# A change to a kernel

A Trainium2 kernel in raw Bass. Each change is traced through the code before it is run; then its result is given, and at the end why.

## The inputs

From the reference program:

~~~python
D_MODEL = 1024
BATCH = 1
SEQ = 256
DEPTH = 2
HEAD_DIM = 64
MIX_WIDTH = D_MODEL
FOX_HEADS = MIX_WIDTH // (4 * HEAD_DIM)
MOBA_HEADS = MIX_WIDTH // (4 * HEAD_DIM)
RWKV_HEADS = MIX_WIDTH // (2 * HEAD_DIM)
FOX_WIDTH = FOX_HEADS * HEAD_DIM
MOBA_WIDTH = MOBA_HEADS * HEAD_DIM
RWKV_WIDTH = RWKV_HEADS * HEAD_DIM
RWKV_DECAY_LORA = 64
RWKV_ICLR_LORA = 64
RWKV_GATE_LORA = 160
RWKV_GN_EPS = 64e-5
FOX_IN = 3 * FOX_WIDTH + FOX_HEADS
MOBA_IN = 3 * MOBA_WIDTH
RWKV_IN = 3 * RWKV_WIDTH + RWKV_DECAY_LORA + RWKV_ICLR_LORA + RWKV_GATE_LORA
IN_WIDTH = FOX_IN + MOBA_IN + RWKV_IN
FOX_QBLOCK = 128
MOBA_BLOCK = 256
MOBA_TOPK = 3
MOBA_QCHUNK = 32
ROPE_THETA = 500000.0
ROPE_DIM = HEAD_DIM // 4
FFN_DIM = 2816
MEM_LEN = 256
XATTN_HEADS = 4
XATTN_HEAD_DIM = 128
XATTN_WIDTH = XATTN_HEADS * XATTN_HEAD_DIM
NORM_EPS = 1e-6
CONV_WIDTH = 512
CONV_KSIZE = 3
ATTN_HEADS = 8
ATTN_WIDTH = ATTN_HEADS * HEAD_DIM
IDX_HEADS = 8
IDX_DIM = 64
INDEX_TOPK = 256
Q_BLOCK = 128
def setup_inputs(seed=0):
    out = dict(first_inputs(seed))
    for name, value in second_inputs(seed + 1).items():
        if name != "x":
            out[name + "_2"] = value
    return out
def setup_inputs(seed=0):
    import zlib
    import numpy as np
    out = dict(_drawn_inputs(seed))
    spreads = {}
    factors = {'ffn1_norm': 2.978,
     'fox_q_gain': 8.0,
     'fox_k_gain': 8.0,
     'moba_q_gain': 8.0,
     'moba_k_gain': 8.0,
     'rwkv_k_k': 4.614,
     'rwkv_ln_w': 4.202,
     'rwkv_ln_b': 3.519,
     'xattn_norm': 8.0,
     'xattn_mem_norm': 8.0,
     'xattn_q_gain': 8.0,
     'xattn_k_gain': 8.0,
     'ffn2_norm': 3.615,
     'q_norm_g_2': 29.268,
     'k_norm_g_2': 32.713,
     'norm_g_2': 2.811,
     'pool_scale_2': 8.0}
    for name, (base, spread) in spreads.items():
        noise = np.random.default_rng([zlib.crc32(name.encode()), seed]).standard_normal(out[name].shape)
        drawn = base * np.exp(spread * noise) if base else spread * noise
        out[name] = __import__('jax').numpy.asarray(drawn.astype(out[name].dtype))
    for name, factor in factors.items():
        out[name] = (out[name] * factor).astype(out[name].dtype)
    return out
~~~

## The kernel

This version passes the check below. Parts that the changes do not touch are left out, as marked.

~~~python
import numpy as np
import concourse.bass as bass
from concourse import mybir
F32 = mybir.dt.float32
F32R = mybir.dt.float32r
BF16 = mybir.dt.bfloat16
I32 = mybir.dt.int32
ACT = mybir.ActivationFunctionType
ALU = mybir.AluOpType
AX = mybir.AxisListType.X
P = 128
S = 256
NT = S // P
# ... lines 14 to 19 left out
HD = 64
# ... lines 21 to 34 left out
PV_MUL, PV_MUK, PV_MUR, PV_MUV, PV_KA, PV_KK, PV_RK, PV_A0, PV_N = 42, 45, 49, 53, 57, 61, 65, 69, 73
# ... lines 36 to 82 left out
class Signal:
    def __init__(self, nc, name, values, known):
        self.sem, self.n, self.values, self.known = nc.alloc_semaphore(name), 0, values, known
    def mark(self, ins, *what):
        self.n += 1
        if self.known:
            assert self.values[what] == self.n, what
        else:
            assert what not in self.values, what
            self.values[what] = self.n
        ins.then_inc(self.sem, 1)
    def __call__(self, *what):
        return self.sem, self.values[what] if self.known else 1
    def last(self):
        return self.sem, self.n
# ... lines 98 to 103 left out
class Program:
    def __init__(self, nc, a, values, known):
# ... lines 106 to 114 left out
        self.rw_pe, self.rw_act, self.rw_dve, self.rw_pool = s["rw_pe"], s["rw_act"], s["rw_dve"], s["rw_pool"]
# ... lines 116 to 135 left out
        self.X = sb("x_res", [P, NT, D], F32)
# ... lines 137 to 144 left out
        self.PS = nc.alloc_psum_tensor("ps", [P, 8 * 512], F32)
        self.places1()
        self.places2()
    def bank(self, b, n=512, nb=1):
        return self.PS[:, b * 512:b * 512 + (n if nb == 1 else nb * 512)]
# ... lines 150 to 152 left out
    def mem(self, *shape):
        n = int(np.prod(shape))
        v = self.arena[:, self.top:self.top + n]
        self.top += n
        assert self.top <= self.arena_n, (self.top, self.arena_n)
        if len(shape) == 1:
            return v
        names = "abcd"[:len(shape)]
        return v.rearrange(f"p ({' '.join(names)}) -> p {' '.join(names)}", **dict(zip(names, shape)))
    def places1(self):
        self.top = 0
        self.XN, hsg = self.mem(NT, D), self.mem(2, NT, 256)
        self.H, self.SG = hsg[:, 0], hsg[:, 1]
# ... lines 166 to 175 stand in the diff
        self.LM = self.BK.rearrange("p a h k -> p (a h k)")[:, 0:3 * S].rearrange("p (i k) -> p i k", i=3)
        self.ZR = self.E2
        self.MK = self.mem(NT, 8, 4, HD)
        t2 = self.mem(2048)
        self.T2 = [t2[:, 1024 * t:1024 * (t + 1)].rearrange("p (a h c) -> p a h c", a=2, h=8) for t in range(NT)]
        self.XG = [xn[:, 1024 + 512 * t:1536 + 512 * t].rearrange("p (h c) -> p h c", h=8) for t in range(NT)]
        flat = lambda x: x.rearrange("p h k -> p (h k)")
        by_token = lambda x: flat(x).rearrange("p (t c) -> p t c", t=NT)
        self.VAL, self.BWE, self.KWE, self.Y, self.G = (self.SGW, by_token(self.AT),
                                                        self.EX.rearrange("p c x -> p (c x)")[:, 0:1024].rearrange(
                                                            "p (t c) -> p t c", t=NT),
                                                        by_token(self.KT), by_token(self.RT))
        self.RHS, self.U = flat(self.E2)[:, 0:512], flat(self.E2)[:, 512:1024]
        self.ST, self.STW = (flat(self.E3)[:, i * 512:(i + 1) * 512].rearrange("p (h c) -> p h c", h=4)
                             for i in range(2))
        lora = flat(self.LORA)
        self.P2, self.GN = lora[:, 0:1024].rearrange("p (t c) -> p t c", t=NT), lora[:, 1024:1536]
        sm = self.SM
        self.CS = sm[:, 128:160].rearrange("p (t a d) -> p t a d", t=NT, a=2)
# ... lines 195 to 201 stand in the diff
        self.mQK = turned.rearrange("p (h k) -> p h k", h=4)
        self.aQT = {True: self.mem(2, S), False: self.mQK[:, 0:2, :]}
        self.aKT = {True: self.mem(2, S), False: self.mQK[:, 2:4, :]}
        mk = self.MK.rearrange("p t h a c -> p (t h a c)")
        four = lambda x: x.rearrange("p (h k) -> p h k", h=4)
# ... lines 207 to 213 left out
        self.MEM = self.mem(8, S)
        both = self.MEM.rearrange("p k s -> p (k s)")
        self.rows_of_mem = self.BK.rearrange("p a h k -> p (a h k)").rearrange("p (t d) -> p t d", t=NT)
# ... lines 217 to 220 left out
        self.xQT, self.xSQ = self.mem(4, S), self.mem(4, S)
        self.xP = [self.mem(2, S) for i in range(4)]
        self.xPT = [self.mem(4 * P) for i in range(4)]
        self.xrq, self.xmx, self.xsm, self.xev = sm[:, 0:8], sm[:, 8:16], sm[:, 32:40], sm[:, 40:42]
        assert self.top <= end - 3072
    def places2(self):
        self.top = 0
        xn = self.mem(NT, D).rearrange("p a b -> p (a b)")
        self.slot = {n: self.mem(NT, 512) for n in SLOTS}
        self.ikw = self.mem(NT, 72)
        self.mg = [[self.mem(NT, 512) for h in range(2)] for branch in range(3)]
        self.rows2, self.PW, self.pv2 = self.mem(Q_N), self.mem(4, P), self.mem(PW_N)
        self.band = self.mem(4, BAND + P)
        self.sQT, self.sKT = (xn[:, i * 1024:(i + 1) * 1024].rearrange("p (h k) -> p h k", h=4) for i in range(2))
        self.sIQT, self.sIKT = self.mem(4, S), self.mem(S)
        flat = lambda n: self.slot[n].rearrange("p t c -> p (t c)")
        by4 = lambda n: flat(n).rearrange("p (k s) -> p k s", k=4)
        self.sSB = [flat("iq").rearrange("p (h k) -> p h k", h=8), self.mem(8, S)]
        self.sPT = [flat("k"), self.mem(16 * P)]
        self.sSQ = [self.sPT[1][:, i * 1024:(i + 1) * 1024].rearrange("p (t c) -> p t c", t=NT) for i in range(2)]
        self.turns = self.mem(3 * 512)
        self.score, self.M2 = ([self.mem(P * (t + 1)) for t in range(NT)] for i in range(2))
        self.SC, self.IK2 = self.SM[:, 128:384], self.SM[:, 256:512]
        self.ZT, self.BG, self.CV, self.POT = (by4(n) for n in ("cx", "cg", "cc", "ag"))
    def sp_program(self):
        sp = self.nc.sync
        turned = self.a["x_turned"].rearrange("p (k s) -> p k s", k=8)
        for u in range(RING):
            unit = self.a["stream"][u].rearrange("p (k n) -> p k n", k=2)
            sp.dma_start(self.XT[:, 2 * u:2 * u + 2, :], turned[:, 2 * u:2 * u + 2, :]).then_inc(self.s_turned[u], 16)
# ... lines 251 to 371 left out
    def pe_turn(self, key, cols, banks, ready, kt0=0):
        pe = self.nc.tensor
        for k, src in enumerate(cols):
            pe.wait_ge(*ready[k * len(ready) // len(cols)])
# ... lines 376 to 476 left out
        key, banks, last = (f, l), self.TURN_BANKS[f], NJ - 1
# ... lines 478 to 509 left out
        self.pe_ffn_out(last, 1, midway=(l, f, 1))
# ... lines 511 to 633 left out
    def act_cols(self, blk, l, g, unit, dst, col, bank, width=512, func=ACT.Copy):
# ... lines 635 to 638 left out
    def act_cols1(self, blk, l, g, unit, dst, col, bank, width=512, func=ACT.Copy):
# ... lines 640 to 643 left out
    def dve_cols(self, blk, l, g, unit, dst, col, bank, width=512):
# ... lines 645 to 648 left out
    def dve_head_norm(self, key, x, nh, hd, tmp, sm, m, gain=None):
# ... lines 650 to 653 left out
        m.mark(dve.tensor_reduce(sm, tmp.rearrange("p (h d) -> p h d", h=nh), AX, ALU.add), key, "sum")
        dve.wait_ge(*m.last())
        m.mark(dve.tensor_scalar(sm, sm, 1.0 / hd, EPS, ALU.mult, ALU.add), key, "mean")
    def dve_head_scale(self, key, x, nh, hd, sm, m, pooled, gain=None):
# ... lines 658 to 664 left out
    def pool_power(self, key, x, m, mean):
        pool = self.nc.gpsimd
        pool.wait_ge(*mean)
# ... lines 668 to 746 left out
    def act_mix_squares(self, l):
        act = self.nc.scalar
        for h in range(2):
            cols = slice(h * 512, (h + 1) * 512)
# ... lines 751 to 754 left out
    def dve_mix_scale(self, l):
# ... lines 756 to 758 left out
        dve.wait_ge(*self.mean_square(("mix", l), "sum"))
# ... lines 760 to 768 left out
    def act_mix_spread(self, l):
        act = self.nc.scalar
        act.wait_ge(*self.rw_pe("rms", l))
# ... lines 772 to 783 left out
    def pv(self, at, i, w=P):
        return self.PV[0:w, at + i:at + i + 1]
# ... lines 786 to 836 left out
    def pe_rw_lora(self, l):
# ... lines 838 to 845 left out
        for i in range(4):
            ins = pe.matmul(self.half((6, 7), i), W[0:64, 2, i * P:(i + 1) * P], self.LM[0:64, 2, :], start=True, stop=True,
                            skip_group_check=True)
# ... lines 849 to 853 left out
    def act_rw_lora(self, l):
        act, m = self.nc.scalar, self.rw_act
        for t in range(NT):
            act.wait_ge(*self.rw_pe("w", l, t))
            m.mark(act.activation(self.SGW[:, t, :], self.bank(4 + t), ACT.Sigmoid), "w", l, t)
        act.wait_ge(*self.rw_pe("a", l))
        for i in range(4):
            m.mark(act.activation(self.AT[:, i, :], self.half((6, 7), i), ACT.Sigmoid, bias=self.pv(PV_A0, i)), "a", l, i)
        act.wait_ge(*self.rw_pe("forget", l))
        m.mark(act.activation(self.Z[:, :, ZF:ZF + 4], self.bank(1)[:, S:S + 8].rearrange("p (t h) -> p t h", t=NT),
                              ACT.Copy), "forget", l)
    def pe_rw_cum(self, l, t):
        pe = self.nc.tensor
        pe.wait_ge(*(self.rw_act("a", l, 3) if t else self.rw_act("w", l, 1)))
        for i in range(4):
            ins = pe.matmul(self.bank(4 + 2 * t)[:, i * P:(i + 1) * P], self.SGW[:, t, i * P:(i + 1) * P],
                            self.c("cums"), start=True, stop=True, skip_group_check=True)
        self.rw_pe.mark(ins, "cum", l, t)
    def act_rw_decay(self, l, t):
        act, m = self.nc.scalar, self.rw_act
        src = self.bank(4 + 2 * t).rearrange("p (h c x) -> p h c x", h=4, c=2)
        chunks = lambda x: x.rearrange("p (h c) x -> p h c x", h=4)[:, :, 2 * t:2 * t + 2, :]
        by_chunk = self.E2.rearrange("p h (c x) -> p (h c) x", c=4)
        act.wait_ge(*self.rw_pe("cum", l, t))
        m.mark(act.activation(chunks(self.E1), src, ACT.Exp), "exp cum", l, t)
        m.mark(act.activation(chunks(by_chunk), src, ACT.Exp, scale=-1.0), "exp -cum", l, t)
# ... lines 880 to 888 left out
    def act_rw_keys(self, l):
        act, m = self.nc.scalar, self.rw_act
        for i in range(4):
            act.wait_ge(*self.rw_dve("mixed", "k", l, i))
            m.mark(act.activation(self.SQ[:, i, :], self.KT[:, i, :], ACT.Square, scale=self.pv(PV_KK, i)), "square", l, i)
    def act_rw_rates(self, l):
        act, m = self.nc.scalar, self.rw_act
        for i in range(4):
            m.mark(act.activation(self.KA[:, i, :], self.AT[:, i, :], ACT.Identity, scale=self.pv(PV_KA, i),
                                  bias=self.pv(PV_OMA, i)), "rate", l, i)
    def pe_rw_length(self, l):
        pe = self.nc.tensor
        pe.wait_ge(*self.rw_act("square", l, 3))
        for i in range(4):
            ins = pe.matmul(self.half((0, 1), i), self.c("head"), self.SQ[:, i, :], start=True, stop=True,
                            skip_group_check=True)
            if i % 2:
                self.rw_pe.mark(ins, "square sum", l, i // 2)
    def dve_rw_length(self, l):
        dve = self.nc.vector
        dve.wait_ge(*self.rw_pe("square sum", l, 1))
        for hp in range(2):
            self.rw_dve.mark(dve.tensor_scalar(self.SQ[:, 2 * hp:2 * hp + 2, :],
                                               self.bank(hp).rearrange("p (h k) -> p h k", h=2), 1e-24, None, ALU.max),
                             "square sum", l, hp)
    def act_rw_length(self, l):
        act, m = self.nc.scalar, self.rw_act
        act.wait_ge(*self.rw_dve("square sum", l, 1))
        m.mark(act.activation(self.SQ, self.SQ, ACT.Ln), "length log", l)
        act.wait_ge(*m("length log", l))
        for hp in range(2):
            m.mark(act.activation(self.SQ[:, 2 * hp:2 * hp + 2, :], self.SQ[:, 2 * hp:2 * hp + 2, :], ACT.Exp, scale=-0.5),
                   "length", l, hp)
    def dve_rw_rates(self, l):
# ... lines 923 to 925 left out
        m.mark(dve.tensor_tensor(self.BK[:, 1], self.KA, self.E2, ALU.mult), "rate e", l)
        m.mark(dve.tensor_tensor(self.AT, self.AT, self.E2, ALU.mult), "a e", l)
    def dve_rw_keys_k(self, l):
        dve, m = self.nc.vector, self.rw_dve
        dve.wait_ge(*m("rate e", l))
        dve.wait_ge(*m("mixed", "k", l, 3))
# ... lines 932 to 950 stand in the diff
        dve.wait_ge(*m("k w", l))
        dve.wait_ge(*self.rw_act("square", l, 3))
        m.mark(dve.tensor_tensor(self.KT, self.KT, self.KA, ALU.mult), "k", l)
    def dve_rw_queries(self, l):
        dve, m = self.nc.vector, self.rw_dve
# ... lines 956 to 962 stand in the diff
        for i in range(4):
            self.rw_act.mark(act.activation(self.RT[:, i, :], self.RT[:, i, :], ACT.Copy, scale=self.pv(PV_RK, i)),
                             "r k", l, i)
    def dve_rw_bonus(self, l):
        dve, m = self.nc.vector, self.rw_dve
        dve.wait_ge(*self.rw_act("r k", l, 3))
        dve.wait_ge(*m("k", l))
        m.mark(dve.tensor_tensor(self.RT, self.RT, self.KT, ALU.mult), "bonus", l)
    def dve_rw_end(self, l, part):
        dve, m = self.nc.vector, self.rw_dve
        wc = self.wc.unsqueeze(3).to_broadcast([P, 4, 4, HD])
        c4 = lambda x: x.rearrange("p h (c x) -> p h c x", c=4)
        dve.wait_ge(*self.rw_act("whole", l))
        if part == 0:
            dve.wait_ge(*m("a w", l))
            m.mark(dve.tensor_tensor(c4(self.E3), c4(self.BK[:, 0]), wc, ALU.mult), "b end", l)
        else:
            dve.wait_ge(*m("k w", l))
            m.mark(dve.tensor_tensor(c4(self.E2), c4(self.BK[:, 1]), wc, ALU.mult), "k end", l)
    def pe_rw_by_token(self, l, name, src, banks, need):
# ... lines 983 to 985 left out
        for t in range(NT):
            for i in range(4):
                ins = pe.transpose(self.bank(banks[t])[:, i * P:(i + 1) * P], src[:, i, t * P:(t + 1) * P], self.c("ident"))
            self.rw_pe.mark(ins, "by token", name, l, t)
    def act_rw_by_token(self, l, name, dst, banks):
        act = self.nc.scalar
        for t in range(NT):
            act.wait_ge(*self.rw_pe("by token", name, l, t))
            self.rw_act.mark(act.activation(dst[:, t, :], self.bank(banks[t]), ACT.Copy), "by token", name, l, t)
    def pe_rw_products(self, l, t, part):
        pe, m = self.nc.tensor, self.rw_pe
# ... lines 997 to 1001 left out
        for pair in range(part[0] // 2, part[-1] // 2 + 1):
            if t:
                for n in (2 * pair, 2 * pair + 1):
                    pe.wait_ge(*self.rw_dve("masked", l, 0, n))
            for i in range(2):
                for a in range(2):
                    for c in range(2):
                        cols = slice(t * P + c * HD, t * P + (c + 1) * HD)
                        for odd in range(2):
                            po = HD * odd
# ... lines 1012 to 1018 stand in the diff
        dve = self.nc.vector
        mask = self.c("mask4").unsqueeze(1).to_broadcast([P, 2, 256])
        for n in part:
            h0 = (0, 1, 4, 5)[n]
            dve.wait_ge(*self.rw_pe("products", l, t, n // 2))
            self.rw_dve.mark(dve.tensor_tensor(self.MK[:, t, h0:h0 + 3:2].rearrange("p h a c -> p h (a c)"),
# ... lines 1025 to 1028 left out
    def where(self, n):
        return self.c(n).bitcast(I32).unsqueeze(1).to_broadcast([P, 8, HD])
    def pool_rw_eye(self, l):
        pool = self.nc.gpsimd
        pool.wait_ge(*self.rw_dve("scaled", "v", l))
        eye = self.c("ident64").unsqueeze(1).to_broadcast([P, 8, HD])
        for t in range(NT):
            self.rw_pool.mark(pool.tensor_copy(self.T2[t][:, 0], eye), "eye", l, t)
    def dve_rw_inv0(self, l, t):
        dve, m, T = self.nc.vector, self.rw_dve, self.T2[t].rearrange("p a h c -> p a (h c)")
        low = self.c("lowT0").bitcast(I32).unsqueeze(1).to_broadcast([P, 4, HD])
        dve.wait_ge(*self.rw_pool("eye", l, t))
        dve.wait_ge(*m("masked", l, t, 3))
        for g in range(2):
            m.mark(dve.copy_predicated(self.T2[t][:, 0, 4 * g:4 * g + 4], low, self.MK[:, t, g::2, 0, :]), "TIT 0", l, t, g)
        dve.wait_ge(*m("TIT 0", l, t, 1))
        m.mark(dve.transpose(T[:, 1], T[:, 0]), "T", l, t, 0)
    def pe_rw_level(self, l, lv):
        pe, m = self.nc.tensor, self.rw_pe
        for t in range(NT):
            pe.wait_ge(*self.rw_dve("T", l, t, lv - 1))
            if lv == 1:
                pe.wait_ge(*self.rw_dve("masked", l, 1, 2 * t))
            for h in range(8):
                for c in range(2):
                    co = slice(c * HD, (c + 1) * HD)
                    ins = pe.matmul(self.x8(t)[co, h, :], self.MK[co, t, 2 * (h % 4) + h // 4, 0, :], self.T2[t][co, 1, h, :],
                                    start=True, stop=True, skip_group_check=True)
            m.mark(ins, "level x", l, t, lv)
        for t in range(NT):
            T, X = self.T2[t], self.XG[t]
# ... lines 1060 to 1062 left out
            for h in range(8):
                for c in range(2):
                    co = slice(c * HD, (c + 1) * HD)
                    pair = (T[co, 0, h, :], X[co, h, :]) if lv < 5 else (X[co, h, :], T[co, 0, h, :])
                    ins = pe.matmul(self.x8(t)[co, h, :], *pair, start=True, stop=True, skip_group_check=True)
            m.mark(ins, "level", l, t, lv)
    def act_rw_level(self, l, lv):
        act = self.nc.scalar
        for t in range(NT):
            act.wait_ge(*self.rw_pe("level x", l, t, lv))
            self.rw_act.mark(act.activation(self.XG[t], self.x8(t), ACT.Copy), "X", l, t, lv)
    def dve_rw_level(self, l, lv):
        dve, m = self.nc.vector, self.rw_dve
        for t in range(NT):
            T = self.T2[t].rearrange("p a h c -> p a (h c)")
            dve.wait_ge(*self.rw_pe("level", l, t, lv))
            m.mark(dve.copy_predicated(self.T2[t][:, int(lv < 5)], self.where(f"low{lv}" if lv < 5 else "up5"), self.x8(t)),
                   "T", l, t, lv)
            if lv < 5:
                dve.wait_ge(*m("T", l, t, lv))
                m.mark(dve.transpose(T[:, 0], T[:, 1]), "turned", l, t, lv)
    def rw_before(self, l, t, c):
        return self.rw_dve("state", l, t, c - 1) if c else self.rw_dve("state", l, t - 1, 1)
    def pool_rw_clear(self, l):
        pool = self.nc.gpsimd
# ... lines 1088 to 1141 stand in the diff
        for h in range(8):
            hc = slice(h * HD, (h + 1) * HD)
            if t == 0 and c:
# ... lines 1145 to 1157 stand in the diff
        self.rw_act.mark(act.activation(self.U[co, :], self.bank(5)[co, :], ACT.Copy), "u", l, t, c)
    def pool_rw_chunk(self, l, t, c):
        pool = self.nc.gpsimd
        if t or c:
            pool.wait_ge(*self.rw_before(l, t, c))
            wc = self.wc[:, :, 2 * t + c].unsqueeze(2).to_broadcast([P, 4, P])
            self.rw_pool.mark(pool.tensor_tensor(self.STW, self.ST, wc, ALU.mult), "decayed", l, t, c)
    def dve_rw_chunk(self, l, t, c):
# ... lines 1166 to 1169 left out
        dve.wait_ge(*self.rw_pe("state", l, t, c))
        ps = self.bank(6, 256).rearrange("p (h d) -> p h d", h=4)
        for g in range(2):
            po = slice(HD * g, HD * (g + 1))
            new = self.ST[po, :, HD * g:HD * (g + 1)]
            if t or c:
                ins = dve.tensor_tensor(new, self.STW[po, :, HD * g:HD * (g + 1)], ps[po], ALU.add)
            else:
                ins = dve.tensor_copy(new, ps[po])
        m.mark(ins, "state", l, t, c)
    def pe_rw_bonus(self, l, b):
        pe = self.nc.tensor
        pe.wait_ge(*self.at_dve(("moba", l, 1), "out"))
        pe.wait_ge(*self.rw_dve("bonus", l))
        for t in range(NT):
            for i in range(4):
                o = 8 * t + 2 * i
                ins = pe.matmul(self.bank(b)[:, o:o + 2], self.RT[:, i, t * P:(t + 1) * P], self.c("ones64"), start=True,
                                stop=True, skip_group_check=True)
        self.rw_pe.mark(ins, "bonus", l)
    def act_rw_bonus_out(self, l, b):
        act = self.nc.scalar
        act.wait_ge(*self.rw_pe("bonus", l))
        self.rw_act.mark(act.activation(self.bonus2, self.bank(b, 16), ACT.Copy), "bonus", l)
    def pe_rw_gate(self, l, t, b):
        pe, W, ts = self.nc.tensor, self.LORA, slice(t * P, (t + 1) * P)
        pe.wait_ge(*self.rw_act("low in", l, 2))
        pe.matmul(self.bank(b), self.LT1[:, ts], W[:, 1, :], start=True, stop=False)
        self.rw_pe.mark(pe.matmul(self.bank(b), self.LT0[64:96, ts], W[64:96, 2, :], start=False, stop=True), "gate", l, t)
    def act_rw_gate(self, l, t, b):
        act = self.nc.scalar
        act.wait_ge(*self.rw_pe("gate", l, t))
        self.rw_act.mark(act.activation(self.G[:, t, :], self.bank(b), ACT.Copy), "gate", l, t)
    def pool_rw_out(self, l, t):
        pool, m = self.nc.gpsimd, self.rw_pool
        x, g = self.P2[:, t, :], self.G[:, t, :]
        h3 = lambda x: x.rearrange("p (h d) -> p h d", h=8)
        pool.wait_ge(self.d_rows, 16 * (l + 1))
        pool.wait_ge(*self.rw_act("bonus", l))
        pool.wait_ge(*self.rw_act("by token", "v", l, t))
        pool.wait_ge(*self.rw_pe("gate", l, 1))
        m.mark(pool.tensor_tensor(h3(x), h3(self.VAL[:, t, :]), self.bonus[t].unsqueeze(2).to_broadcast([P, 8, HD]),
                                  ALU.mult), "out 0", l, t)
        pool.wait_ge(*m.last())
        m.mark(pool.tensor_tensor(x, x, self.rows[:, R_LB:R_LB + 512], ALU.add), "out 1", l, t)
        pool.wait_ge(*m.last())
# ... lines 1216 to 1231 stand in the diff
        m.mark(dve.tensor_reduce(ss, self.GN.rearrange("p (h d) -> p h d", h=8), AX, ALU.add), "gn squares", l, t)
        dve.wait_ge(*m.last())
        m.mark(dve.tensor_scalar(ss, ss, 1.0 / HD, GN_EPS, ALU.mult, ALU.add), "gn var", l, t)
        Y = self.Y[:, t, :]
        dve.wait_ge(*self.rw_pool("out 3", l, t))
        m.mark(dve.tensor_tensor(Y, Y, self.G[:, t, :], ALU.mult), "gn 0", l, t)
    def dve_rw_norm(self, l, t):
        dve, m, Y, ss = self.nc.vector, self.rw_dve, self.Y[:, t, :], self.var[t]
        y3 = Y.rearrange("p (h d) -> p h d", h=8)
        dve.wait_ge(*self.rw_pool(("gn rstd", l, t)))
        dve.wait_ge(*m("gn 0", l, t))
        m.mark(dve.tensor_tensor(y3, y3, ss.unsqueeze(2).to_broadcast([P, 8, HD]), ALU.mult), "gn 1", l, t)
        dve.wait_ge(*m.last())
# ... lines 1245 to 1251 stand in the diff
    def pool_rw_norm(self, l, t):
        self.pool_power(("gn rstd", l, t), self.var[t], self.rw_pool, self.rw_dve("gn var", l, t))
    def aq(self, fox):
        return 0 if fox else 256
    def at_columns(self, q):
# ... lines 1257 to 1259 left out
    def act_at_squares(self, l, q):
# ... lines 1261 to 1263 left out
        if not q:
            act.wait_ge(*self.at_dve("sum", l, True))
        self.at_act.mark(act.activation(self.asq.rearrange("p (t c) -> p t c", t=NT), self.at_columns(q), ACT.Square),
                         "squares", l, q)
    def dve_at_norm(self, l, q):
        dve, m, sm = self.nc.vector, self.at_dve, self.at_lengths(q)
        dve.wait_ge(*self.at_act("squares", l, q))
        m.mark(dve.tensor_reduce(sm, self.asq.rearrange("p (h d) -> p h d", d=HD), AX, ALU.add), "sum", l, q)
        dve.wait_ge(*m.last())
        m.mark(dve.tensor_scalar(sm, sm, 1.0 / HD, EPS, ALU.mult, ALU.add), "mean", l, q)
    def pool_at_norm(self, l, q):
        self.pool_power(("length", l, q), self.at_lengths(q), self.at_pool, self.at_dve("mean", l, q))
    def dve_at_scale(self, l, q):
        dve, m, x = self.nc.vector, self.at_dve, self.at_columns(q)
        x4 = x.rearrange("p t (h d) -> p t h d", d=HD)
        sm = self.at_lengths(q).rearrange("p (t h) -> p t h", t=NT)
        gain = R_GQ if q else R_GK
        dve.wait_ge(*self.at_pool(("length", l, q)))
        m.mark(dve.tensor_tensor(x4, x4, sm.unsqueeze(3).to_broadcast([P, NT, 8, HD]), ALU.mult), "scaled", l, q)
        dve.wait_ge(*m.last())
        dve.wait_ge(self.d_rows, 16 * (l + 1))
        m.mark(dve.tensor_tensor(x, x, self.rows[:, gain:gain + 512].unsqueeze(1).to_broadcast([P, NT, 512]), ALU.mult),
               "gained", l, q)
    def dve_at_rope(self, l, q):
# ... lines 1288 to 1291 left out
        cb, sb = (self.CS[:, :, i, :].unsqueeze(2).to_broadcast([P, NT, 4, 8]) for i in range(2))
# ... lines 1293 to 1300 left out
        dve.tensor_tensor(x1, x1, v[:, 0], ALU.subtract)
        m.mark(dve.tensor_tensor(x2, v[:, 2], v[:, 1], ALU.add), "roped", l, q)
# ... lines 1303 to 1357 left out
        m.mark(act.activation(ab, ab, ACT.Exp, scale=-1.0), "exp", l)
        act.wait_ge(*m.last())
        m.mark(act.activation(ab, ab, ACT.Ln, bias=1.0), "log", l)
# ... lines 1361 to 1391 left out
    def pe_at_logs(self, l):
# ... lines 1393 to 1395 left out
        for st in range(NT):
            for h in range(4):
                po, o = HD * (h % 2), h // 2 * S
                ins = pe.matmul(self.bank(7)[po:po + HD, o + st * P:o + S], self.LN[:, st, h:h + 1].to_broadcast([P, HD]),
                                self.c("cum")[:, st * S + st * P:(st + 1) * S], start=st == 0 and h < 2, stop=st == 1,
                                skip_group_check=True)
# ... lines 1402 to 1406 left out
    def pe_at_scores(self, l, fox, qt):
# ... lines 1408 to 1420 left out
        for h in range(4):
            hp, po = h // 2, HD * (h % 2)
            ins = pe.matmul(outs[h], self.aQT[fox][po:po + HD, hp, qs], self.aKT[fox][po:po + HD, hp, 0:nk], start=hp == 0,
                            stop=not fox, skip_group_check=True)
        for h in range(4 if fox else 0):
            r = HD * (h % 2)
            ins = pe.matmul(outs[h], self.c("cum")[r:r + 1, P:S], self.CR[r:r + 1, h // 2, 0:nk], start=False, stop=True,
                            skip_group_check=True)
# ... lines 1429 to 1458 left out
        before = {(True, 0): self.rw_act("exp -cum", l, 1), (True, 1): self.at_dve(("fox", l, 0), "out"),
                  (False, 0): self.at_dve(("moba", l, 0), "masked", 1)}
# ... lines 1461 to 1490 left out
    def dve_mem(self, l, part):
        dve, (hi, lo), (k, n) = self.nc.vector, self.mem_place(part), self.MEM_PARTS[part]
        dve.wait_ge(*self.turned_hi(("mem", l), part))
        self.turned_lo.mark(dve.tensor_tensor(lo, self.MEM[:, k:k + n, :], hi.bitcast(F32), ALU.subtract),
                            ("mem", l), part)
    def pe_kv(self, l, part, u):
        pe, n, b = self.nc.tensor, u, 2 if part else 0
        pe.wait_ge(*self.turned_lo(("mem", l), min(n, 2)))
# ... lines 1499 to 1505 left out
    def act_kv(self, l, part):
        act, m, b = self.nc.scalar, self.kv_act, 2 if part else 0
        if part == 0:
            act.wait_ge(*self.rstd(("mem", 0)))
# ... lines 1510 to 1513 left out
    def dve_kv_norm(self, l, part):
        dve, x, sm, m = self.nc.vector, self.kK.rearrange("p t c -> p (t c)"), self.SM[:, 400:408], self.kv_dve
# ... lines 1516 to 1564 left out
    def pe_xa_values(self, l, i):
# ... lines 1566 to 1570 left out
        for n in range(2):
            h = 2 * hp + n
            for k in range(NT):
                ins = pe.matmul(self.bank(hp)[:, n * S + t * P:n * S + (t + 1) * P], self.kV[:, k, h * P:(h + 1) * P],
                                self.xPT[i][:, (2 * n + k) * P:(2 * n + k + 1) * P], start=k == 0, stop=k == NT - 1,
                                skip_group_check=True)
        self.xa_pe.mark(ins, "values", l, i)
    def pe_xo(self, l, h, half, between=None):
# ... lines 1579 to 1667 left out
    def dve_xa_whole(self, l, i):
        dve, sm = self.nc.vector, self.xsm[:, 2 * i:2 * i + 2]
        dve.wait_ge(*self.xa_act("exp", l, i, 1))
        self.xa_dve.mark(dve.reciprocal(sm, sm), "whole", l, i)
    def pool_xa_probs(self, l, i):
        pool, sm = self.nc.gpsimd, self.xsm[:, 2 * i:2 * i + 2]
# ... lines 1674 to 1776 left out
    def pe_mix(self, l):
# ... lines 1778 to 1783 left out
        queries, keys, values = (self.pe_z(l, g) for g in (1, 2, 3))
        next(queries)
        next(queries)
        self.pe_rw_lora(l)
        next(queries)
        next(queries)
# ... lines 1790 to 1816 left out
        pe.wait_ge(*self.rw_dve("square sum", l, 1))
# ... lines 1818 to 1839 left out
        self.pe_rw_by_token(l, "b", self.E3, (5, 7), [self.rw_act("by token", "v", l, 1), self.rw_dve("b end", l)])
        self.pe_rw_level(l, 3)
        self.pe_rw_by_token(l, "k", self.E2, (5, 7), [self.rw_act("by token", "b", l, 1), self.rw_dve("k end", l)])
        self.pe_rw_level(l, 4)
        self.pe_rw_bonus(l, 3)
        self.pe_rw_gate(l, 0, 2)
# ... lines 1846 to 1852 stand in the diff
        self.pe_rw_state(l, 0, 0)
        self.pe_kv(l, 1, 0)
        self.pe_rw_rhs(l, 0, 1)
        self.pe_rw_early(l, 0, 1)
        self.pe_rw_u(l, 0, 1)
# ... lines 1858 to 1860 left out
        self.pe_rw_rhs(l, 1, 0)
        self.pe_rw_early(l, 1, 0)
        self.pe_rw_u(l, 1, 0)
        self.pe_kv(l, 1, 3)
        self.pe_rw_state(l, 1, 0)
# ... lines 1866 to 1872 stand in the diff
        self.pe_rw_state(l, 1, 1)
        for h in range(2):
            self.pe_wo_a(l, h, 0)
            self.pe_wo_a(l, h, 1)
        self.pe_turn(("wo_b", l), [[self.Y[:, t, k * P:(k + 1) * P] for t in range(NT)] for k in range(4)], (4, 5, 6, 7),
# ... lines 1878 to 1882 left out
    def act_mix(self, l):
# ... lines 1884 to 1920 left out
        self.act_rw_mix(l, "k", self.KT, PV_OMK)
# ... lines 1922 to 1930 left out
        self.act_rw_mix(l, "r", self.RT, PV_OMR)
# ... lines 1932 to 1982 left out
    def dve_mix(self, l):
# ... lines 1984 to 2019 left out
        self.dve_rw_mix(l, "k", self.KT, PV_MUK)
# ... lines 2021 to 2033 left out
        self.dve_rw_mix(l, "r", self.RT, PV_MUR)
# ... lines 2035 to 2064 left out
        self.dve_rw_bonus(l)
        self.dve_split(1)
        self.dve_rw_level(l, 4)
        self.dve_rw_level(l, 5)
        self.dve_split(1)
        self.dve_rw_chunk(l, 0, 0)
# ... lines 2071 to 2087 stand in the diff
        self.dve_split(1)
        self.dve_turn(("wo_b", l), 4, (4, 5, 6, 7), kt0=4)
        self.dve_split(3)
        for h in range(2):
            self.dve_add_half(l, "mix", h, (2 * h, 2 * h + 1), 1.0, self.unit(l, "wo_b") + 2 * h + 1)
            if h == 0:
                self.dve_early_turn("xa", l)
                self.dve_split(2)
    def pool_mix(self, l):
# ... lines 2097 to 2099 left out
        if l == 0:
            self.pool_rstd(("mem", 0), 1)
# ... lines 2102 to 2142 left out
    def pe_unit_keys(self):
# ... lines 2144 to 2147 left out
        for kt in range(8):
            h, low = hi[:, kt * 72:(kt + 1) * 72], lo[:, kt * 72:(kt + 1) * 72]
            pe.matmul(out, h, self.AHI[:, kt, :], start=kt == 0, stop=False, skip_group_check=True)
            pe.matmul(out, h, self.ALO[:, kt, :], start=False, stop=False, skip_group_check=True)
# ... lines 2152 to 2231 left out
    def dve_sp_mean(self, l, name):
        dve, m, i = self.nc.vector, self.sp_dve, ("k", "q").index(name)
        sm = self.SM[:, 16 * i:16 * i + 16]
        dve.wait_ge(*self.sp_act("squares", l, name))
        dve.wait_ge(*m.last())
        m.mark(dve.tensor_reduce(sm, self.sSQ[i].rearrange("p t (h d) -> p (t h) d", d=HD), AX, ALU.add), "sum", l, name)
        dve.wait_ge(*m.last())
        m.mark(dve.tensor_scalar(sm, sm, 1.0 / HD, EPS, ALU.mult, ALU.add), "mean", l, name)
# ... lines 2240 to 2273 left out
        bank, slot = (4 + h % 2, h // 2) if qt == 0 else (4 + 2 * (h // 4) + h % 2, (h // 2) % 2)
        return self.bank(bank)[:, slot * nk:(slot + 1) * nk], first
    def pe_sp_scores(self, l, qt, index):
# ... lines 2277 to 2285 left out
        A = self.sIQT if index else self.sQT
        for h in range(8):
            out, po = self.sp_rows(qt, h)
            B = self.sIKT if index else self.sKT[:, h // 2, :]
            ins = pe.matmul(out, A[po:po + HD, h // 2, qs], B[po:po + HD, 0:nk], start=True, stop=True,
                            skip_group_check=True)
# ... lines 2292 to 2301 left out
        for n, (ps, sb) in enumerate(self.sp_banks(qt)):
# ... lines 2303 to 2337 left out
        for n, (ps, sb) in enumerate(self.sp_banks(qt)):
# ... lines 2339 to 2378 left out
        for half in range(2):
# ... lines 2380 to 2411 left out
    def pe_pool_band(self, l, half):
# ... lines 2413 to 2418 left out
        for g in range(2 * half, 2 * half + 2):
            o, x = (g % 2) * S, self.slot["pu"][:, :, g * P:(g + 1) * P]
            pe.matmul(self.bank(3)[:, o:o + BAND], x[:, 0], self.band[:, g, 0:BAND], start=g % 2 == 0, stop=False,
                      skip_group_check=True)
            ins = pe.matmul(self.bank(3)[:, o + P:o + S], x[:, 1], self.band[:, g, BAND:], start=False, stop=True,
                            skip_group_check=True)
# ... lines 2425 to 2568 left out
        before = (DEPTH - 1, "ffn2") if l == 0 else (l - 1, "out")
# ... lines 2570 to 2639 left out
        for half in range(2):
# ... lines 2641 to 2885 left out
    def act_load_rows(self, l):
# ... lines 2887 to 2891 left out
        if l == 0:
            act.dma_start(self.rows_of_mem, a["mem"].rearrange("(t p) d -> p t d", p=P)).then_inc(self.d_memrows, 16)
        act.dma_start(self.rows, a["rows1"][l].to_broadcast([P, R_N])).then_inc(self.d_rows, 16)
# ... lines 2895 to 2904 left out
    def act_load2(self, l):
# ... lines 2906 to 2914 left out
        act.dma_start(self.rows2, a["rows2"][l].to_broadcast([P, Q_N])).then_inc(self.d_rows2, 16)
# ... lines 2916 to 2998 left out
    both = np.stack([w_in[:, :FFN].reshape(D, NJ, 256), w_in[:, FFN:].reshape(D, NJ, 256)], 2)
    both = both.reshape(4, 2, P, NJ, 512).transpose(3, 0, 2, 1, 4).reshape(NJ, 4, P, 1024)
# ... lines 3001 to 3077 left out
~~~

## The check

Each version is built for the chip and then run in the instruction-level simulator with its race detector on. The run must end, and the outputs must be finite and agree with the reference within bounds. A version can fail by a data race, a semaphore race, a deadlock, NaN or inf, wrong values, a read of memory that it has not written, or a refusal by the build. The simulator fills memory that was never written with NaN and refuses most reads of bytes that still belong to an earlier tile. The race detector takes semaphore waits and drains, with what follows from them, as order. Queue order serves between TensorE's matmuls and transposes, except in the row-tile case below; on another engine it does not order a compute instruction's write after an earlier compute instruction's read, whatever the distance. It also counts as data races, when nothing orders them, two engines on one PSUM bank and 32-partition quadrant, reads included; two matmuls from different row tiles of one tiling mode into one bank and quadrant; and two Pool instructions in which different Q7 cores both read or both write the same 16 partitions, the cores being counted from each operand's start partition. A wait on an engine's compute instruction covers its earlier compute instructions. Most reads of SBUF or PSUM bytes last written under another tensor's name are refused, padding included.

## Change 1, to the kernel above

~~~diff
--- before.py
+++ after.py
@@ -166,10 +166,11 @@
         xn = self.XN.rearrange("p a b -> p (a b)")
         self.rows, self.LORA, self.PV, self.Z = self.mem(R_N), self.mem(3, 512), self.mem(96), self.mem(NT, ZN)
         self.LT0, self.LT1, self.wide = self.mem(S), self.mem(S), self.top
-        self.AR, self.BK = self.mem(2, 4, S), self.mem(2, 4, S)
+        ar, self.BK = self.mem(8, S), self.mem(2, 4, S)
+        self.AR = ar.rearrange("p (h t) (q x) -> p h (t q) x", h=4, q=4).rearrange("p h (c a) x -> p h c a x", a=2)
         self.EX, self.E2, self.E3 = self.mem(16, HD + 1), self.mem(4, S), self.mem(4, S)
         self.E1, self.EB = self.EX[:, :, 1:HD + 1], self.EX[:, :, 0:HD]
-        self.XT = self.AR.rearrange("p a h k -> p (a h) k")
+        self.XT = ar
         self.SGW, self.AT, self.KT, self.RT = self.mem(NT, 512), self.mem(4, S), self.mem(4, S), self.mem(4, S)
         self.VT, self.KA = (xn[:, i * 1024:(i + 1) * 1024].rearrange("p (h k) -> p h k", h=4) for i in range(2))
         self.SQ = hsg.rearrange("p a t b -> p (a t b)").rearrange("p (h k) -> p h k", h=4)
@@ -195,7 +196,8 @@
         self.LF, self.LN = (sm[:, o:o + 8].rearrange("p (t h) -> p t h", t=NT) for o in (176, 184))
         self.part = sm[:, 192:196]
         self.wc = sm[:, 224:240].rearrange("p (h c) -> p h c", h=4)
-        self.bonus, self.var, self.MU = ([sm[:, o + 8 * t:o + 8 * t + 8] for t in range(NT)] for o in (240, 256, 272))
+        self.bonus, self.var = ([sm[:, o + 8 * t:o + 8 * t + 8] for t in range(NT)] for o in (240, 256))
+        self.MU = [[sm[:, o + 8 * t:o + 8 * t + 8] for o in (272, 408)] for t in range(NT)]
         self.bonus2 = sm[:, 240:256]
         two = lambda x: x.rearrange("p (h k) -> p h k", h=2)
         turned = hsg.rearrange("p a t b -> p (a t b)")
@@ -932,19 +934,21 @@
         m.mark(dve.tensor_tensor(self.BK[:, 1], self.BK[:, 1], self.KT, ALU.mult), "k w", l)
     def dve_rw_keys(self, l):
         dve, m = self.nc.vector, self.rw_dve
-        A, B, K = self.AR[:, 0], self.BK[:, 0], self.KT
+        A, B, K = self.AR[:, :, :, 0, :], self.BK[:, 0], self.KT
+        chunks = lambda x: x.rearrange("p (c x) -> p c x", c=4)
         for i in range(4):
             if i % 2 == 0:
                 dve.wait_ge(*self.rw_act("length", l, i // 2))
-            m.mark(dve.scalar_tensor_tensor(A[:, i, :], K[:, i, :], self.pv(PV_KK, i), self.SQ[:, i, :], ALU.mult,
+            m.mark(dve.scalar_tensor_tensor(A[:, i], chunks(K[:, i, :]), self.pv(PV_KK, i), chunks(self.SQ[:, i, :]), ALU.mult,
                                             ALU.mult), "kk", l, i)
         dve.wait_ge(*m("a e", l))
         dve.wait_ge(*m.last())
-        m.mark(dve.tensor_tensor(B, A, self.AT, ALU.mult), "b w", l)
+        split = lambda x: x.rearrange("p h (c x) -> p (h c) x", c=4)
+        by_chunk = self.AR.rearrange("p h c a x -> p (h c) a x")[:, :, 0, :]
+        m.mark(dve.tensor_tensor(split(B), by_chunk, split(self.AT), ALU.mult), "b w", l)
         dve.wait_ge(*self.rw_act("exp cum", l, 1))
         dve.wait_ge(*self.rw_pool("ones", l))
         dve.wait_ge(*m.last())
-        by_chunk = A.rearrange("p h (c x) -> p (h c) x", c=4)
         m.mark(dve.scalar_tensor_tensor(by_chunk, by_chunk, -1.0, self.EB, ALU.mult, ALU.mult), "a w", l)
     def dve_rw_keys_end(self, l):
         dve, m = self.nc.vector, self.rw_dve
@@ -956,7 +960,8 @@
         dve.wait_ge(*self.rw_act("exp cum", l, 1))
         dve.wait_ge(*m("mixed", "r", l, 3))
         by_chunk = lambda x: x.rearrange("p h (c x) -> p (h c) x", c=4)
-        m.mark(dve.tensor_tensor(by_chunk(self.AR[:, 1]), by_chunk(self.RT), self.E1, ALU.mult), "r w", l)
+        queries = self.AR.rearrange("p h c a x -> p (h c) a x")[:, :, 1, :]
+        m.mark(dve.tensor_tensor(queries, by_chunk(self.RT), self.E1, ALU.mult), "r w", l)
     def act_rw_bonus(self, l):
         act = self.nc.scalar
         act.wait_ge(*self.rw_dve("r w", l))
@@ -1012,7 +1017,7 @@
                             ins = pe.matmul(self.bank(4 + 2 * pair + odd)[c * HD:(c + 1) * HD,
                                                                           i * 256 + a * P:i * 256 + (a + 1) * P],
                                             self.BK[po:po + HD, a, 2 * pair + i, cols],
-                                            self.AR[po:po + HD, 0:2, 2 * pair + i, cols],
+                                            self.AR[po:po + HD, 2 * pair + i, 2 * t + c, :, :],
                                             start=True, stop=True, skip_group_check=True)
             m.mark(ins, "products", l, t, pair)
     def dve_rw_products(self, l, t, part):
@@ -1088,54 +1093,56 @@
         pool.wait_ge(*self.rw_pe("by token", "b", l, 1))
         self.rw_pool.mark(pool.memset(self.ST, 0.0), "clear", l)
     def rw_within(self, l, t, c, h, which, start):
-        co, hc = slice(c * HD, (c + 1) * HD), slice(h * HD, (h + 1) * HD)
-        return self.nc.tensor.matmul(self.bank(4 if which == 2 else 7)[co, hc], self.MK[co, t, h, which, :],
+        co, hc, o = slice(c * HD, (c + 1) * HD), slice(h * HD, (h + 1) * HD), HD * (which == 3)
+        return self.nc.tensor.matmul(self.bank((4, 7)[c])[o:o + HD, hc], self.MK[co, t, h, which, :],
                                      self.VAL[co, t, hc], start=start and h == 0, stop=False, skip_group_check=True)
+    def pe_rw_first(self, l):
+        pe = self.nc.tensor
+        pe.wait_ge(*self.rw_dve("T", l, 1, 5))
+        pe.wait_ge(*self.rw_act("by token", "v", l, 1))
+        pe.wait_ge(*self.rw_act("by token", "k", l, 1))
+        for h in range(8):
+            for half in range(2):
+                ins = self.rw_within(l, 0, half, h, 2, True)
+        self.rw_pe.mark(ins, "rhs", l, 0, 0)
     def pe_rw_rhs(self, l, t, c):
-        pe, m = self.nc.tensor, self.rw_pe
-        co, cols = slice(c * HD, (c + 1) * HD), slice(t * P + c * HD, t * P + (c + 1) * HD)
-        if t == 0 and c == 0:
-            pe.wait_ge(*self.rw_dve("T", l, 1, 5))
-            pe.wait_ge(*self.rw_act("by token", "v", l, 1))
-            for h in range(8):
-                for half in range(2):
-                    ins = self.rw_within(l, 0, half, h, 2, True)
-        else:
-            pe.wait_ge(*self.rw_before(l, t, c))
-            for i in range(4):
-                ins = pe.matmul(self.bank(4)[co, i * P:(i + 1) * P], self.AR[:, 0, i, cols], self.ST[:, i, :],
-                                start=False, stop=True, skip_group_check=True)
-        m.mark(ins, "rhs", l, t, c)
+        pe = self.nc.tensor
+        pe.wait_ge(*self.rw_before(l, t, c))
+        for i in range(4):
+            ins = pe.matmul(self.bank((4, 7)[c])[:, i * P:(i + 1) * P],
+                            self.AR[:, i, 2 * t + c, :, :].rearrange("p a x -> p (a x)"), self.ST[:, i, :],
+                            start=False, stop=True, skip_group_check=True)
+        self.rw_pe.mark(ins, "rhs", l, t, c)
     def pe_rw_early(self, l, t, c):
-        pe = self.nc.tensor
-        co, cols = slice(c * HD, (c + 1) * HD), slice(t * P + c * HD, t * P + (c + 1) * HD)
-        if t == 0 and c == 0:
-            pe.wait_ge(*self.rw_act("by token", "k", l, 1))
-        for h in range(8 if t == 0 or c == 0 else 0):
+        pe, co = self.nc.tensor, slice(c * HD, (c + 1) * HD)
+        for h in range(8):
             hc, po, i = slice(h * HD, (h + 1) * HD), HD * (h % 2), h // 2
             pe.matmul(self.bank(6)[po:po + HD, i * HD:(i + 1) * HD], self.KWE[co, t, hc], self.VAL[co, t, hc],
                       start=h < 2, stop=False, skip_group_check=True)
-        if t and c == 0:
-            pe.wait_ge(*self.rw_dve("gn centred", l, 0))
-        if t or c:
-            for i in range(4):
-                pe.matmul(self.bank(7)[co, i * P:(i + 1) * P], self.AR[:, 1, i, cols], self.ST[:, i, :],
-                          start=c == 0 and i == 0, stop=False, skip_group_check=True)
     def pe_rw_u(self, l, t, c):
         pe, co = self.nc.tensor, slice(c * HD, (c + 1) * HD)
         pe.wait_ge(*self.rw_act("rhs", l, t, c))
+        if t == 1 and c == 0:
+            pe.wait_ge(*self.rw_dve("gn centred", l, 0, 1))
         for h in range(8):
             hc = slice(h * HD, (h + 1) * HD)
             ins = pe.matmul(self.bank(5)[co, hc], self.T2[t][co, 0, 4 * (h % 2) + h // 2, :], self.RHS[co, hc], start=True,
                             stop=True, skip_group_check=True)
-            self.rw_within(l, t, 1 - c, h, 3, c == 0)
+            if c == 0:
+                self.rw_within(l, t, 1, h, 3, True)
+            elif t == 0:
+                self.rw_within(l, 0, 0, h, 3, False)
         self.rw_pe.mark(ins, "u", l, t, c)
     def pe_rw_state(self, l, t, c):
         pe, co = self.nc.tensor, slice(c * HD, (c + 1) * HD)
         pe.wait_ge(*self.rw_act("u", l, t, c))
+        if t == 0 and c:
+            pe.wait_ge(*self.rw_dve("gn centred", l, 0, 0))
         if t == 0 or c == 0:
             for h in range(8):
                 hc, po, i = slice(h * HD, (h + 1) * HD), HD * (h % 2), h // 2
+                if t == 0 and c:
+                    self.rw_within(l, 1, 0, h, 3, True)
                 ins = pe.matmul(self.bank(6)[po:po + HD, i * HD:(i + 1) * HD], self.BWE[co, t, hc], self.U[co, hc],
                                 start=False, stop=True, skip_group_check=True)
             self.rw_pe.mark(ins, "state", l, t, c)
@@ -1145,13 +1152,13 @@
                 self.rw_within(l, 1, 0, h, 2, True)
             if t and c == 0:
                 self.rw_within(l, 1, 1, h, 2, True)
-            ins = pe.matmul(self.bank(7)[co, hc], self.MK[co, t, h, 1, :], self.U[co, hc],
+            ins = pe.matmul(self.bank((4, 7)[c])[HD:P, hc], self.MK[co, t, h, 1, :], self.U[co, hc],
                             start=t == 0 and c == 0 and h == 0, stop=True, skip_group_check=True)
         self.rw_pe.mark(ins, "y", l, t, c)
     def act_rw_chunk_rhs(self, l, t, c):
         act, co = self.nc.scalar, slice(c * HD, (c + 1) * HD)
         act.wait_ge(*self.rw_pe("rhs", l, t, c))
-        self.rw_act.mark(act.activation(self.RHS[co, :], self.bank(4)[co, :], ACT.Copy), "rhs", l, t, c)
+        self.rw_act.mark(act.activation(self.RHS[co, :], self.bank((4, 7)[c])[0:HD, :], ACT.Copy), "rhs", l, t, c)
     def act_rw_chunk_u(self, l, t, c):
         act, co = self.nc.scalar, slice(c * HD, (c + 1) * HD)
         act.wait_ge(*self.rw_pe("u", l, t, c))
@@ -1216,16 +1223,19 @@
         pool.wait_ge(*self.rw_act("gate", l, t))
         m.mark(pool.tensor_tensor(x, x, g, ALU.mult), "out 2", l, t)
         m.mark(pool.tensor_tensor(g, g, self.rows[:, R_LW:R_LW + 512], ALU.mult), "out 3", l, t)
-    def dve_rw_centre(self, l, t):
-        dve, m, MU = self.nc.vector, self.rw_dve, self.MU[t]
-        h3 = lambda x: x.rearrange("p (h d) -> p h d", h=8)
-        dve.wait_ge(*self.rw_pe("y", l, t, 1))
-        m.mark(dve.tensor_reduce(MU, h3(self.bank(7)), AX, ALU.add), "gn sum", l, t)
-        dve.wait_ge(*m.last())
-        m.mark(dve.tensor_scalar(MU, MU, 1.0 / HD, None, ALU.mult), "gn mean", l, t)
-        dve.wait_ge(*m.last())
-        m.mark(dve.tensor_tensor(h3(self.Y[:, t, :]), h3(self.bank(7)), MU.unsqueeze(2).to_broadcast([P, 8, HD]),
-                                 ALU.subtract), "gn centred", l, t)
+    def dve_rw_centre(self, l, t, c):
+        dve, m, MU = self.nc.vector, self.rw_dve, self.MU[t][c][HD:P]
+        y = self.bank((4, 7)[c])[HD:P, :].rearrange("p (h d) -> p h d", h=8)
+        if t == 0 and c == 0:
+            dve.wait_ge(*self.rw_pe("u", l, 0, 1))
+        else:
+            dve.wait_ge(*self.rw_pe("y", l, t, c))
+        m.mark(dve.tensor_reduce(MU, y, AX, ALU.add), "gn sum", l, t, c)
+        dve.wait_ge(*m.last())
+        m.mark(dve.tensor_scalar(MU, MU, 1.0 / HD, None, ALU.mult), "gn mean", l, t, c)
+        dve.wait_ge(*m.last())
+        m.mark(dve.tensor_tensor(self.Y[c * HD:(c + 1) * HD, t, :].rearrange("p (h d) -> p h d", h=8), y,
+                                 MU.unsqueeze(2).to_broadcast([HD, 8, HD]), ALU.subtract), "gn centred", l, t, c)
     def dve_rw_squares(self, l, t):
         dve, m, ss = self.nc.vector, self.rw_dve, self.var[t]
         dve.wait_ge(*self.rw_act("gn square", l, t))
@@ -1245,7 +1255,7 @@
         m.mark(dve.tensor_tensor(Y, Y, self.P2[:, t, :], ALU.add), "out", l, t)
     def act_rw_norm(self, l, t):
         act = self.nc.scalar
-        act.wait_ge(*self.rw_dve("gn centred", l, t))
+        act.wait_ge(*self.rw_dve("gn centred", l, t, 1))
         if t:
             act.wait_ge(*self.rw_dve("gn squares", l, 0))
         self.rw_act.mark(act.activation(self.GN, self.Y[:, t, :], ACT.Square), "gn square", l, t)
@@ -1846,7 +1856,7 @@
         self.pe_rw_level(l, 5)
         pe.wait_ge(*self.rw_act("bonus", l))
         self.pe_rw_gate(l, 1, 3)
-        self.pe_rw_rhs(l, 0, 0)
+        self.pe_rw_first(l)
         self.pe_rw_early(l, 0, 0)
         self.pe_rw_u(l, 0, 0)
         self.pe_kv(l, 0, 3)
@@ -1866,7 +1876,6 @@
         self.pe_kv_keys(l, 0)
         self.pe_kv_keys(l, 1)
         self.pe_rw_rhs(l, 1, 1)
-        self.pe_rw_early(l, 1, 1)
         self.pe_wo_a_turn(l, 0)
         self.pe_rw_u(l, 1, 1)
         self.pe_wo_a_turn(l, 2)
@@ -2071,17 +2080,19 @@
         self.dve_split(1)
         self.dve_kv_norm(l, 0)
         self.dve_split(1)
+        self.dve_rw_centre(l, 0, 0)
         self.dve_rw_chunk(l, 0, 1)
-        self.dve_rw_centre(l, 0)
+        self.dve_rw_centre(l, 0, 1)
         self.dve_kv_norm(l, 1)
         self.dve_split(2)
         self.dve_rw_squares(l, 0)
         self.dve_rw_chunk(l, 1, 0)
+        self.dve_rw_centre(l, 1, 0)
         self.dve_split(1)
         self.dve_rw_norm(l, 0)
         self.dve_turn(("wo_a", l), 2, (2, 3))
         self.dve_turn(("wo_a", l), 2, (2, 3), kt0=2)
-        self.dve_rw_centre(l, 1)
+        self.dve_rw_centre(l, 1, 1)
         self.dve_rw_squares(l, 1)
         self.dve_split(1)
         self.dve_rw_norm(l, 1)
~~~

### Trace

1. The diff, hunk by hunk.
   - places1: `ar` is [P,8,256]. `AR` becomes a 5-D view of it, `XT` is `ar`.
   - SM: `MU[t][c]` lies at columns 272+8t and 408+8t.
   - `dve_rw_keys`, `dve_rw_queries`: kk, b w, a w and r w use the new AR view.
   - `pe_rw_products`: new moving operand.
   - `rw_within`, new `pe_rw_first`, `pe_rw_rhs`, `pe_rw_early`, `pe_rw_u`, `pe_rw_state`: bank 4 serves chunk c=0 and bank 7 serves c=1. Partitions 0:64 hold rhs, 64:128 hold y.
   - `act_rw_chunk_rhs`: reads partitions 0:64 and writes RHS[co].
   - `dve_rw_centre`: per chunk. `act_rw_norm` waits for the c=1 mark.
   - `pe_mix`: `pe_rw_first` replaces rhs(0,0), early(1,1) goes. `dve_mix`: four centre calls.

2. AR view. "(h t) (q x)" with h=4, q=4 gives t=2, x=64; (t q) has strides 256 and 64 with q=4, so it merges to 8 steps of 64. Splitting (c a) with a=2 gives offset 512h+128c+64a+x, 2048 in all, the same space. (h c) merges too: 4 steps of 128 make 512. Arena size is unchanged.

3. Keys. `A[:, i]` is [P,4,64] with step 128, and `chunks(K[:, i, :])` is [P,4,64]. Chunk c holds tokens 64c..64c+63, and `by_chunk` has 16 rows against EB's 16. b w reads a=0 after `m.last()` of kk; a w overwrites in place after `m.last()` of b w. r w fills a=1. All elements are written before products read them. Shapes and values close.

4. Do kk writes now touch XT k-tiles that are still being read? Before, kk wrote tiles 0..3 and r w wrote 4..7; now both write all eight. kk waits for `rw_act("length", ...)`, which follows PE's "square sum", so every PE read issued before `pe_rw_length` is complete. The place of `pe_rw_length` among the generators of `pe_z` is in left-out lines. The printed lines show no XT reader after it. This stays a residual risk, not a finding.

5. Products. The moving operand is [64,2,64] at chunk 2t+c, the same 128 columns in order (a side, r side) as before. MK index 0..3 keeps its meaning: b·a, b·r, k·a, k·r.

6. Row tiles. `rw_within` takes rows co and writes bank (4,7)[c], so among the chunk chain's 64-row matmuls bank 4 sees only row tile 0 and bank 7 only row tile 64. The state products AR·ST use 128 rows, another tiling mode. Bank 5 is split by co in both rows and output. Bank 6 changes row tile between chunks, but `rw_before` in rhs precedes each early, so DVE's state read, and with it the earlier matmuls, are done. This closes.

7. Chunk (0,0). `pe_rw_first` waits for T(1,5) and for by-token v and k (the latter read bank 7). It writes bank 4[0:64] and bank 7[0:64]; `start` at h=0 clears those two quadrants of each bank, later heads overwrite disjoint columns. ACT copies bank 4[0:64] to RHS[0:64]. u(0,0) waits for that, then writes the k·r part of chunk 1 to bank 7[64:128] with start at h=0; quadrants 2,3 only, so the rhs bits in 0,1 survive. state(0,0) writes y to bank 4[64:128] with start at h=0. The initial state is zero, so no AR·ST is owed.

8. Chunk (0,1). rhs: stationary AR[:, i, 1] is [128,128], columns (a, x), so outputs 0:64 are a·ST and 64:128 are r·ST; ST's block columns i*128+64*odd match hc. start=False adds on set bits in both halves. u(0,1) adds `rw_within(l, 0, 0, h, 3, False)` onto bank 4[64:128], whose bits y(0,0) set. y(0,0) is then complete: U part plus V part. centre(0,0) waits for u(0,1), marked after that loop. This closes the odd-looking wait.

9. Can bank 4[64:128] be restarted under centre(0,0)? state(0,1) waits for `"gn centred", l, 0, 0` before `rw_within(l, 1, 0, h, 3, True)`. The which=2 start in the same call touches bank 4[0:64], whose ACT reader finished before u(0,0). y(0,1) adds to bank 7[64:128]; centre(0,1) waits for it. Both closed.

10. Chunk (1,0). rhs adds to bank 4 in all quadrants, both halves having been begun in state(0,1). u(1,0) waits for `"gn centred", l, 0, 1` before starting bank 7[64:128]. state(1,0) starts bank 7[0:64], last read by ACT for rhs(0,1), which u(0,1) waited for. y(1,0) adds with start False. Middle trip is right.

11. Chunk (1,1). rhs adds to bank 7; u adds no within term, since c=1, t=1. The k·r part was written in u(1,0), k·a in state(1,0). y(1,1) adds and centre(1,1) follows. The removed early(1,1) would only have done r·ST, now in rhs. centre(1,0) reads bank 4[64:128] after y(1,0); wo_a turns use banks 2,3. The wo_b turn into banks 4..7 takes finished Y, hence follows both centres by data; its wait arguments are left out.

12. Does anything wait in a circle? DVE runs centre(0,0) before chunk(0,1). centre needs u(0,1), which needs rhs(0,1) and state(0,0), already on DVE. PE's state(0,1) needs centre(0,0), then chunk(0,1) follows. centre(0,1) needs y(0,1) and comes before u(1,0)'s wait is due; chunk(1,0) is later on DVE. ACT's norm(0) needs only centre(0,1), as before. No cycle.

13. Operand legality. centre reads PSUM 64:128 with MU at SBUF 64:128 and writes Y at 0 or 64, 64 partitions each. The Trainium skill's VectorE page treats an output's start quadrant separately from the inputs', and its hang needs two SBUF tensor inputs in different quadrants; here one input is PSUM. ACT's copy from 0:64 to 64:128 likewise has one start address per operand. TensorE outputs stay at 0 or 64.

14. Y earlier. Y[0:64, 0] overlays KT and is now written after u(0,1). KT was last read by DVE's bonus, which `pe_rw_bonus` waited for; u comes after it on PE. No printed reader of KT remains. MU columns 408:424 sit beside `SM[:, 400:408]` of the kv norm without overlap; other printed uses in this layer stay below 408, while layer 2's SC and IK2 are another phase. Each MU half is written by its own reduce and waited with `m.last()`.

15. Marks. "gn centred" now has four names, and the printed waiters (PE twice, ACT once) use them. rhs(0,0) is marked once, in `pe_rw_first`. ACT's wait for c=1 covers c=0.

16. Weighing. No printed line gives a fault. The riskiest new access is the restart of bank 4[64:128] for chunk (1,0), closed by `pe.wait_ge(*self.rw_dve("gn centred", l, 0, 0))`. Residual risks are the unseen XT readers of step 4 and unseen users of AR or SM 408:424. The forecast is a pass.

Verdict before the run: it passes the check (chance of passing: 80 in 100).

### Result

The version failed with a data race.

~~~text
PsumBankConflict: PSUM bank conflict (core 0): DVE READ(ps) and the earlier PE WRITE(ps) both use PSUM bank 4, partitions 64-95, and nothing orders them: the earlier instruction is PE instruction #2041 and engine DVE is only synchronized with PE instructions through #2040.
Prior Instruction I-2363 :  PE Matmult out=[dt.float32@ps_set+264640:[[4096, 64], [1, 64]]] in=[dt.float32@arena_set+17980:[[31112, 64], [1, 64]], dt.float32@arena_set+23612:[[31112, 64], [1, 64]]] start_tensor_calc=False stop_tensor_calc=False tile_size=(64, 64) tile_position=(0, 64) 
Current Instruction I-14337 : DVE TensorReduce wait:S[rw_pe]>=48 out=[dt.float32@small_set+33040:[[512, 64], [1, 8]]] in=[dt.float32@ps_set+264192:[[4096, 64], [64, 8], [1, 64]]] op=AluOpType.add axis=AxisListType.X  update:S[rw_dve]++1
~~~

## Trying a fix

The message sets a DVE reduce over PSUM bank 4, partitions 64-127 (`rw_pe` at 48), against PE matmul #2041; DVE is synchronized only through #2040. The matmul has `tile_position=(0, 64)`, and 264640 - 264192 = 448 = 7 * 64: head 7 of `self.rw_within(l, 0, 0, h, 3, False)` in `pe_rw_u(l, 0, 1)`. Its reader is `dve_rw_centre(l, 0, 0)`. The loop issues it after the head's bank 5 matmul, yet `ins` keeps the latter, so the "u" mark sits one instruction early. Step 8 took a mark written after the loop for one that covers it. The change's `elif` branch set this off. A repair must mark the within-matmul; binding it to `ins` adds no wait. The `c == 0` branch needs none: its bank 7 result is read after "y".

~~~diff
--- before.py
+++ after.py
@@ -1132,5 +1132,5 @@
                 self.rw_within(l, t, 1, h, 3, True)
             elif t == 0:
-                self.rw_within(l, 0, 0, h, 3, False)
+                ins = self.rw_within(l, 0, 0, h, 3, False)
         self.rw_pe.mark(ins, "u", l, t, c)
     def pe_rw_state(self, l, t, c):
~~~

The mark "u" for chunk (0, 1) moves to #2041, so the same count 48 covers all eight additions into bank 4 as well as the bank 5 matmuls that ACT reads. The number of marks is unchanged, no wait is added, and none stands between the two matmuls, so no new cycle arises. The next writer of those partitions already waits for "gn centred". Unseen users of SM columns 408 to 424, or a later fault hidden by this one, remain the risk; a pass is likely. Chance of passing: 84 in 100.

The patched version passed the check.

The run confirms that carrying the "u" increment on head 7's within-matmul closes the conflict, and the check finds no second fault behind it; the patched version was not run on a chip. It cures the fault. The ACT copy of u for chunk (0, 1) now also waits for that last matmul, which it does not read. The word "must" in the try is too strong: issuing the within-matmul before the bank 5 matmul of the same head would also have put it under the "u" increment. No other printed mark needs mending.

## Why change 1 failed

The rule is the check's own: a wait on a compute instruction covers the one that carries the increment and the engine's earlier compute instructions, never a later one. Before the change the same trailing call stood in this loop, but the centre read bank 7 after `self.rw_pe("y", l, t, 1)`, a mark set later on PE. What set the conflict off is therefore the new wait of `dve_rw_centre(l, 0, 0)` for "u", not the `elif` branch by itself, as the try has it.

A chip could be harmed too: the Trainium skill's PSUM page says a TensorE write and a VectorE read in one bank and quadrant at the same time raise `PSUM_COLLISION` and can give wrong data, and the reduce could also miss head 7's last term (not run).

The trace in hindsight. Step 8 went wrong: "centre(0,0) waits for u(0,1), marked after that loop. This closes the odd-looking wait." The mark call stands after the loop, but its increment belongs to `ins`, and what `ins` holds was not checked.

Step 16 repeats the error with "No printed line gives a fault" and names the restart of bank 4 as the riskiest access, though the unguarded one is the new early read. Step 12's account of waits finds no cycle, which stands, but it shows nothing about coverage of the last matmul.

To carry over. When a consumer waits on a semaphore mark, and above all when it is moved to an earlier one, find the exact instruction that carries the increment. When that is a compute instruction, check that the last write which the consumer must follow, in the bank and quadrants it reads, is that instruction or an earlier compute instruction of the same engine, or is ordered before the consumer in another way; a mark call after a loop may hold an instruction that is not the loop's last.
